# A change to a kernel

A Trainium2 kernel in raw Bass. Each change is traced through the code before it is run; then its result is given, and at the end why.

## The inputs

From the reference program:

~~~python
D_MODEL = 1024
BATCH = 1
SEQ = 128
DEPTH = 2
DEC_BATCH = 1
DEC_SEQ = 256
PAST_LEN = 128
GRID_W = 64
HEAD_DIM = 64
N_Q_HEADS = 8
N_KV_HEADS = 2
GROUP = N_Q_HEADS // N_KV_HEADS
ATT_W = N_Q_HEADS * HEAD_DIM
KV_W = N_KV_HEADS * HEAD_DIM
N_FREQ = HEAD_DIM // 4
ROPE_THETA = 10000.0
CONV_W = 512
POOL_W = 512
POOL_SIZES = (2, 4, 8, 16)
POOL_GROUPS = 4
POOL_GC = POOL_W // POOL_GROUPS
N_BRANCH = 4
BRANCH_W = 512
D_FF = -(-(8 * D_MODEL) // (3 * 256)) * 256
BLOCK = 128
WINDOW = 128
EPS = 1e-6
NEG = -1e30
kernel_name = "hybrid_diffusion_prefix_trunk_step"
_drawn_inputs = setup_inputs
def setup_inputs(seed: int = 0) -> dict:
    key = jax.random.key(seed)
    ks = jax.random.split(key, 32)
    n = lambda k, s, sc: jax.random.normal(k, s, jnp.float32) * sc
    n_in = 2 * ATT_W + 4 * KV_W + 3 * CONV_W + POOL_W + N_BRANCH * D_MODEL
    cshape = (DEC_BATCH, DEPTH, PAST_LEN, N_KV_HEADS, HEAD_DIM)
    return {
        'x_prompt': n(ks[0], (BATCH, SEQ, D_MODEL), 1.0),
        'x_sample': n(ks[1], (DEC_BATCH, DEC_SEQ, D_MODEL), 1.0),
        'cache_k_attn': n(ks[2], cshape, 1.0),
        'cache_v_attn': n(ks[3], cshape, 1.0),
        'cache_k_win': n(ks[4], cshape, 1.0),
        'cache_v_win': n(ks[5], cshape, 1.0),
        'c': n(ks[6], (DEC_BATCH, D_MODEL), 1.0),
        'c_ctx': n(ks[7], (D_MODEL,), 1.0),
        'w_mod': n(ks[8], (DEPTH, D_MODEL, 6 * D_MODEL), 0.5 * D_MODEL ** -0.5),
        'b_mod': n(ks[9], (DEPTH, 6 * D_MODEL), 0.01),
        'g_mix': 1.0 + n(ks[10], (DEPTH, D_MODEL), 0.02),
        'g_ffn': 1.0 + n(ks[11], (DEPTH, D_MODEL), 0.02),
        'w_in': n(ks[12], (DEPTH, D_MODEL, n_in), D_MODEL ** -0.5),
        'gq_attn': 1.0 + n(ks[13], (DEPTH, HEAD_DIM), 0.02),
        'gk_attn': 1.0 + n(ks[14], (DEPTH, HEAD_DIM), 0.02),
        'gq_win': 1.0 + n(ks[15], (DEPTH, HEAD_DIM), 0.02),
        'gk_win': 1.0 + n(ks[16], (DEPTH, HEAD_DIM), 0.02),
        'sink_win': n(ks[17], (DEPTH, N_Q_HEADS), 0.5),
        'conv_w': n(ks[18], (DEPTH, 3, CONV_W), 3 ** -0.5),
        'pool_w': n(ks[19], (DEPTH, POOL_GROUPS, POOL_GC, POOL_GC), POOL_GC ** -0.5),
        'pool_scale': 1.0 + n(ks[20], (DEPTH, POOL_W), 0.1),
        'w_branch': n(ks[21], (DEPTH, N_BRANCH, BRANCH_W, D_MODEL), BRANCH_W ** -0.5),
        'w_out': n(ks[22], (DEPTH, D_MODEL, D_MODEL), D_MODEL ** -0.5),
        'w_gate_up': n(ks[23], (DEPTH, D_MODEL, 2 * D_FF), D_MODEL ** -0.5),
        'w_down': n(ks[24], (DEPTH, D_FF, D_MODEL), D_FF ** -0.5),
    }
def setup_inputs(seed=0):
    import zlib
    import numpy as np
    out = dict(_drawn_inputs(seed))
    spreads = {}
    factors = {'cache_k_attn': 6.536,
     'cache_v_attn': 5.238,
     'cache_k_win': 5.266,
     'cache_v_win': 4.307,
     'b_mod': 3.164,
     'g_mix': 2.835,
     'g_ffn': 7.342,
     'gq_attn': 8.0,
     'gk_attn': 2.848,
     'gq_win': 8.0,
     'gk_win': 2.725,
     'sink_win': 8.0,
     'pool_scale': 2.87}
    for name, (base, spread) in spreads.items():
        noise = np.random.default_rng([zlib.crc32(name.encode()), seed]).standard_normal(out[name].shape)
        drawn = base * np.exp(spread * noise) if base else spread * noise
        out[name] = __import__('jax').numpy.asarray(drawn.astype(out[name].dtype))
    for name, factor in factors.items():
        out[name] = (out[name] * factor).astype(out[name].dtype)
    return out
~~~

## The kernel

This version passes the check below. Parts that the changes do not touch are left out, as marked.

~~~python
from contextlib import ExitStack
import numpy as np
import concourse.bass as bass
import concourse.mybir as mybir
P = 128
F32 = mybir.dt.float32
F32R = mybir.dt.float32r
ALU = mybir.AluOpType
ACT = mybir.ActivationFunctionType
AXX = mybir.AxisListType.X
DEPTH = 2
D = 1024
DC = D // P
T_LAT, T_CTX = 256, 128
T = T_LAT + T_CTX
TT = T // P
PAST = 128
HD = 64
# ... lines 19 to 23 left out
CW = 512
CC = CW // P
# ... lines 26 to 28 left out
EPS = 1e-6
NEG = -1e30
SCALE = HD ** -0.5
# ... lines 32 to 37 left out
RING = 4
# ... lines 39 to 76 left out
def plan():
    units, slab_of = [], []
    def add(kind, indices, K, slab):
# ... lines 80 to 89 left out
        for kind, c0 in (("u", C_U), ("gb", C_GB), ("gc", C_GC), ("pv", C_PV)):
# ... lines 91 to 102 left out
    for s in range(4):
        k0 = 0
        for q, K in enumerate((6, 6, 5, 5)):
            add("down", (2 * s, 2 * s + 1), K, ("down", s, k0, K))
            for u in units[-2:]:
                u.update(k0=k0, first=q == 0, last=q == 3)
            k0 += K
    base = {}
    for n, u in enumerate(units):
        base.setdefault(u["kind"], n)
    U = len(units)
# ... lines 114 to 134 stand in the diff
        if k % 2 == 0:
            j = k // 2
            now += [("probsT", j - 1)] if 0 < j <= 24 else []
            now += [("scores", j)] if j < 24 else []
        else:
            j = (k - 1) // 2
            now += [("attn", j - 1)] if j >= 1 else []
            now += [("scale", j)] if j < 24 else []
        steps.append(now)
    n_attn = range(P0, base["gate"] + 32)
    weight = sum(units[n]["K"] for n in n_attn)
# ... lines 146 to 153 left out
    for x, at in enumerate((3, 5, 8, 10, 12, 14)):
# ... lines 155 to 166 left out
UNITS, SLABS, HOOKS, BASE, LAST_UNIT = plan()
U, S = len(UNITS), len(SLABS)
# ... lines 169 to 173 left out
    def __init__(self, sem, per_layer, before=0, step=1):
        self.sem, self.per_layer, self.before, self.step = sem, per_layer, before, step
    def __call__(self, l, k):
        return self.sem, (l * self.per_layer + (k + self.before + 1)) * self.step
class Steps:
    def __init__(self, sem, sizes, name):
        self.sem, self.sizes, self.name = sem, sizes, name
        self.offset, self.n, self.marks = 0, 0, []
    def made(self, instruction):
        instruction.then_inc(self.sem, 1)
        self.n += 1
        return self.sem, self.offset + self.n
# ... lines 186 to 193 left out
def program(nc, io, sizes):
    with ExitStack() as ctx:
        base = (nc.sbuf_base + 63) // 64 * 64
        top = base
        def place(name, shape, dt=F32, at=None):
            nonlocal top
            size = 4 * int(np.prod(shape[1:]))
            size = (size + 31) // 32 * 32
            if at is None:
                at, top = top, top + size
            place.end = at + size
            return nc.alloc_sbuf_tensor_at(name, shape, dt, offset=at)
# ... lines 206 to 211 left out
        G = top
        f_hi = place("f_hi", [P, FC, T], F32R)
        f_lo = place("f_lo", [P, FC, T], F32R)
        br_hi = place("br_hi", [P, 16, T], F32R, at=G)
        br_lo = place("br_lo", [P, 16, T], F32R, at=G + 16 * T * 4)
        Z = G + 2 * 16 * T * 4
        merged = place("merged", [P, DC, T], at=Z)
        gate_t = place("gate_t", [P, 4, T], at=Z + DC * T * 4)
        assert place.end <= top
        Q1, Q2 = G + 8 * T * 4, G + 24 * T * 4
        q_sq = place("q_sq", [P, 2, T], at=Q1)
        q_raw = place("q_raw", [P, 3, T], at=place.end)
        q_rot = place("q_rot", [P, T_LAT], at=place.end)
        pw = place("pw", [P, CC, P], at=place.end)
        assert place.end <= Q1 + 8 * T * 4
        v_t = place("v_t", [P, 2, T], at=Q2)
        q_mix = place("q_mix", [P, 2, T], at=place.end)
        k_past = place("k_past", [P, 2, KVW], at=place.end)
        k_out = place("k_out", [P, 2, KVW], at=place.end)
# ... lines 231 to 243 stand in the diff
        tok = place("tok", [P, TT, D], at=G)
        vec_raw = place("vec_raw", [NV, DEPTH, P], at=G + TT * D * 4)
        c_raw = place("c_raw", [2 * DC, P], at=place.end)
        start_w = place("start_w", [P, 4, SLAB], at=place.end)
        assert place.end <= Z
# ... lines 249 to 251 left out
        x_acc = place("x_acc", [P, T], at=place.end)
        keys = place("keys", [P, 2, PAST + T])
        vals = place("vals", [P, 2, 1 + TT, KVW])
        A0 = top
        prob = place("prob", [P, 2, 2, PAST + T_LAT])
# ... lines 257 to 261 left out
        ff_f = place("ff_f", [P, 2, T], at=place.end)
        assert place.end <= top
# ... lines 264 to 270 left out
        mod_row = place("mod_row", [P, 2, 2 * P])
        sink = place("sink", [P, DEPTH, NQ])
# ... lines 273 to 281 stand in the diff
        def psum(name, shape):
            return ctx.enter_context(nc.psum_tensor(name, shape, F32))
        bank = psum("bank", [P, RING, 512])
        sc = psum("sc", [P, 2, 512])
        tr = psum("tr", [P, 2, 512])
        def signal(name, per_layer, before=0, step=1):
            return Signal(ctx.enter_context(nc.semaphore(name)), per_layer, before, step)
        slab_in = [signal(f"slab_in{s}", S // RING, step=32) for s in range(RING)]
        start_in = [signal(f"start_in{s}", 0, step=32) for s in range(6)]
        mod_in = [signal(f"mod_in{s}", (10, 6)[s], step=32) for s in range(2)]
        next_in = signal("next_in", 8, step=32)
        unit_done = signal("unit_done", U, before=RING)
# ... lines 294 to 300 stand in the diff
        scores = signal("scores", 24)
        probs_turned = signal("probs_turned", 24)
# ... lines 303 to 307 left out
        pooled = signal("pooled", 4)
# ... lines 309 to 332 left out
        lo_ready = signal("lo_ready", U, before=8)
        vec_ready = signal("vec_ready", 1)
        x_ms_ready = signal("x_ms_ready", 2)
        x_normed = signal("x_normed", 16)
# ... lines 337 to 343 stand in the diff
        attn_ready = signal("attn_ready", 24)
        mod_ready = signal("mod_ready", 16)
        next_ready = signal("next_ready", 8, before=8)
        gain_ready = signal("gain_ready", 2)
        conv_ready = signal("conv_ready", 4)
        conv_split = signal("conv_split", 4)
        pool_ready = signal("pool_ready", 4)
        pool_split = signal("pool_split", 4)
# ... lines 352 to 358 left out
        dve_step = ctx.enter_context(nc.semaphore("dve_step"))
        x_rs_ready = signal("x_rs_ready", 2)
        q_rs_ready = signal("q_rs_ready", 10)
        x_summed = signal("x_summed", 16, before=8)
        pads_zeroed = signal("pads_zeroed", 2)
        pool_step = ctx.enter_context(nc.semaphore("pool_step"))
# ... lines 365 to 373 left out
        def load_vector(engine, k):
            rows = [
                (V_BMOD, 48, io["b_mod"]), (V_GMIX, 8, io["g_mix"]), (V_GFFN, 8, io["g_ffn"]),
                (V_CONV, 12, io["conv_w"]), (V_PSC, 4, io["pool_scale"]),
            ]
            if k < 5:
                r, n, src = rows[k]
                src = src.rearrange("l a (k p) -> (a k) l p", p=P) if k == 3 else src.rearrange("l (k p) -> k l p", p=P)
                engine.dma_start(vec_raw[r:r + n, :, :], src).then_inc(vectors_in.sem, 16)
            elif k < 9:
                g = k - 5
                src = io[("gq_attn", "gk_attn", "gq_win", "gk_win")[g]].unsqueeze(1).unsqueeze(0)
                engine.dma_start(vec_raw[V_GAIN + g:V_GAIN + g + 1, :, :].rearrange("a l (r c) -> a l r c", r=2),
                                 src.broadcast_to([1, DEPTH, 2, HD])).then_inc(vectors_in.sem, 16)
            else:
                src = io["sink_win"].rearrange("l h -> (l h)").unsqueeze(0)
                engine.dma_start(sink[:, :, :].rearrange("p l h -> p (l h)"), src.broadcast_to([P, DEPTH * NQ]))\
                    .then_inc(vectors_in.sem, 16)
# ... lines 392 to 397 left out
        def run_hooks(engine, l, n, it, hook, takes):
            hooks = HOOKS[n]
# ... lines 400 to 407 left out
        def load_mod(engine, w, l, columns, done):
            src = io["w_mod"][l].rearrange("(k p) c -> p k c", p=P)
            to = w.rearrange("p (k c) -> p k c", k=DC)
            for k in (slice(4, 8), slice(0, 4)):
                engine.dma_start(to[:, k, :], src[:, k, columns]).then_inc(done, 16)
# ... lines 413 to 421 left out
        def _(sp):
            def slab(l, s, it=0, per=0):
                slot = s % RING
                before, wrap = (s - RING) % S, U if s < RING else 0
                sp.wait_ge(*lo_ready(l, LAST_UNIT[before] - wrap + it * (2 * per)))
                dst, done = raw[:, slot, :], slab_in[slot].sem
                def load(to, rows):
                    sp.dma_start(to, rows).then_inc(done, 16)
                def columns(w, c0, n=256, K=DC, r0=0):
                    to = dst[:, 0:K * n].rearrange("p (k c) -> p k c", k=K)
# ... lines 432 to 435 left out
                if what[0] == "in":
                    c0 = bass.ds(what[1] + it * (2 * D), 256) if per else what[1]
                    w = io["w_in"][l].rearrange("(k p) c -> p k c", p=P)
                    to = dst.rearrange("p (k c) -> p k c", k=DC)
# ... lines 440 to 442 left out
                elif what[0] == "pair":
                    w = io["w_in"][l].rearrange("(k p) c -> p k c", p=P)
                    to = dst.rearrange("p (k g c) -> p k g c", k=DC, g=2)
                    for g in (1, 0):
                        load(to[:, :, g, :], w[:, :, what[1] + 256 * g:what[1] + 256 * g + P])
                elif what[0] in ("branch", "heads"):
                    _, branch, c0 = what
                    to = dst[:, 0:4 * 256].rearrange("p (k c) -> p k c", k=4)
# ... lines 451 to 461 left out
                elif what[0] == "gu":
                    w = io["w_gate_up"][l].rearrange("(k p) c -> p k c", p=P)
                    to = dst.rearrange("p (k c) -> p k c", k=DC)
# ... lines 465 to 482 left out
            with sp.Fori(0, DEPTH) as l:
                for s in range(0, a0):
                    if s == stores:
                        for m, name in enumerate(("attn", "win")):
# ... lines 487 to 489 left out
                            sp.dma_start(io["v_" + name][0, l].rearrange("t h c -> t (h c)"), vals[:, m, TT, :]).then_inc(kv_stored.sem, 16)
# ... lines 491 to 501 left out
            for t in range(TT):
                sp.wait_ge(*evicted(0, 2 * DEPTH + 2 * t + 1))
                to = io["y_sample"][0, P * t:P * t + P, :] if t < 2 else io["y_prompt"][0]
                sp.dma_start(to, tok[:, t, :]).then_inc(y_stored.sem, 16)
            sp.wait_ge(*kv_stored(DEPTH - 1, 0))
            sp.wait_ge(*y_stored(0, TT - 1))
        @block.tensor
        def _(pe):
            def parts(n, k):
                K = UNITS[n]["K"]
# ... lines 512 to 535 left out
            def unit(l, n, it=0, per=0):
                u = UNITS[n]
                pe.wait_ge(*lo_ready(l, n + it * per))
                first, last = u.get("first", True), u.get("last", True)
# ... lines 540 to 543 left out
            def three_units(l, n, chunk_ready):
                for m in range(n, n + 3):
                    pe.wait_ge(*lo_ready(l, m))
# ... lines 547 to 575 left out
            reader = {}
            def claim(b):
                if reader.get(b):
                    pe.wait_ge(*reader[b])
            def hook(l, what, i, it):
                if what == "mod":
# ... lines 582 to 587 left out
                    mod_matmul(sc[:, slot, :], mod_w[:, slot, :], mod_sum.sem)
                elif what == "sel":
                    pe.wait_ge(*mod_row_ready(l, mod_index(i, it)))
                    mod_select(sc[:, i % 2, :], mod_row[:, i % 2, :], mod_col.sem)
# ... lines 592 to 598 left out
                elif what == "stat":
                    pe.wait_ge(*q_copied(l, i))
                    claim(1)
                    pe.matmul(tr[:, 1, 0:T_LAT], const[:, K_PERM:K_PERM + P], q_raw[:, i % 3, LAT], start=True, stop=True)
                    for t in range(TT):
                        ins = pe.matmul(tr[:, 1, T_LAT + 2 * t:T_LAT + 2 * t + 2], q_sq[:, i % 2, P * t:P * t + P],
                                        const[:, K_HEAD:K_HEAD + 2], start=True, stop=True)
                    ins.then_inc(q_stat.sem, 1)
                    reader[1] = q_mixed(l, i)
                elif what == "rnorm":
                    pe.wait_ge(*q_rs_ready(l, i))
                    claim(0)
                    for t in range(TT):
# ... lines 612 to 620 stand in the diff
                    for t in range(TT):
                        ins = pe.transpose(tr[:, 0, P * t:P * t + P], v_t[:, i, P * t:P * t + P], ident)
# ... lines 623 to 629 stand in the diff
                elif what == "cache":
                    pe.wait_ge(*past_in(l, 0))
                    claim(1)
                    pe.transpose(tr[:, 1, 0:P], k_past[:, i, :], ident).then_inc(past_turned.sem, 1)
# ... lines 634 to 640 stand in the diff
                    ks = slice(0, PAST + T_LAT) if t < 2 else slice(PAST + T_LAT, PAST + T)
                    for g in range(2):
                        a = slice(64 * g, 64 * g + 64)
                        ins = pe.matmul(sc[:, g, 0:ks.stop - ks.start], q[a, 4 * m + c, P * t:P * t + P], keys[a, m, ks],
# ... lines 645 to 655 left out
                elif what == "attn":
# ... lines 657 to 661 left out
                    reader[0] = attn_ready(l, i)
                    tiles = (0, 1, 2) if t < 2 else (3,)
                    for b, v in enumerate(tiles):
                        for g in range(2):
                            ins = pe.matmul(tr[64 * g:64 * g + 64, 0, 384:512], vals[:, m, v, 64 * g:64 * g + 64],
                                            prob_t[:, i % 2, g, b, :], start=b == 0, stop=v == tiles[-1])
                    ins.then_inc(attn_out.sem, 1)
# ... lines 669 to 675 stand in the diff
                    ins.then_inc(pooled.sem, 1)
            def after(l, n, it=0):
                run_hooks(pe, l, n, it, hook, ("mod_next", "sel_next"))
            pe.nop().then_inc(unit_done.sem, RING)
            pe.wait_ge(*loaded(0, 2))
            pe.transpose(tr[:, 1, 0:2 * DC], c_raw[:, :], const[0:2 * DC, K_ID:K_ID + 2 * DC]).then_inc(turned.sem, 1)
            pe.wait_ge(*tok_in(0, TT - 1))
            for k in range(DC):
                if k >= RING:
                    pe.wait_ge(*x_ready(0, k - RING - 8))
                for t in range(TT):
# ... lines 687 to 689 left out
            for l in range(DEPTH):
                if l:
                    pe.wait_ge(*evicted(0, 2 * l - 1))
                pe.transpose(tr[:, 0, P * l:P * l + NV], vec_raw[:, l, :], const[0:NV, K_ID:K_ID + NV]).then_inc(turned.sem, 1)
# ... lines 694 to 708 left out
            with pe.Fori(0, DEPTH) as l:
                reader.clear()
# ... lines 711 to 716 left out
                for n in range(3, N_AC):
                    if n == N_G + 4:
# ... lines 719 to 726 stand in the diff
                    for n in range(N_AC, N_AC + 16):
                        if n == N_AC + 4:
# ... lines 729 to 744 left out
                for n in range(N_D, U):
                    if n < N_D + 8 and n % 2 == 0:
                        pe.wait_ge(*ff_split(l, UNITS[n]["k0"] + UNITS[n]["K"] - 1))
                    unit(l, n)
            pe.wait_ge(*x_ready(DEPTH - 1, 15))
            for k in range(2 * TT):
                if k >= RING:
                    pe.wait_ge(*evicted(0, 2 * DEPTH + (k - RING)))
# ... lines 753 to 757 left out
        def _(act):
            def split(l, n, it=0, per=0, spi=0):
                u = UNITS[n]
                s = u["slab"]
                act.wait_ge(*slab_in[s % RING](l, s // RING + it * (spi // RING)))
                act.wait_ge(*unit_done(l, n - RING + it * per))
                to, src = weights_of(n, w_hi)
                act.copy(to, src).then_inc(hi_ready.sem, 1)
            def post(l, n, it=0, per=0):
# ... lines 767 to 782 left out
                act.wait_ge(*unit_done(l, n + it * per))
                if kind == "norm":
# ... lines 785 to 787 left out
                    if i >= 3:
                        act.wait_ge(*q_mixed(l, i - 3))
# ... lines 790 to 792 left out
                elif kind == "u":
                    act.copy(cu[:, i % 2, :], ps).then_inc(conv_in.sem, 1)
                elif kind == "gb":
                    act.copy(cgb[:, i % 2, :], ps).then_inc(conv_in.sem, 1)
                elif kind == "pv":
                    if i == 0:
                        act.wait_ge(*pads_zeroed(l, 1))
                    if i >= 2:
                        act.wait_ge(*pooled(l, i - 2))
                    act.copy(pin[:, i % 2, 16:16 + T_LAT], ps[:, LAT])
# ... lines 803 to 809 stand in the diff
            def square(l, k):
                act.wait_ge(*x_ready(l, k))
                act.wait_ge(*x_summed(l, k - 2))
                act.activation(x_sq[:, k % 2, :], x[:, k % 8, :], ACT.Square).then_inc(x_squared.sem, 1)
            def hook(l, what, i, it):
# ... lines 815 to 822 left out
                elif what == "mod":
# ... lines 824 to 827 left out
                    act.copy(mod_row[:, i % 2, :], sc[:, i % 2, 0:2 * P]).then_inc(mod_row_ready.sem, 1)
# ... lines 829 to 839 left out
                elif what == "kout":
                    act.wait_ge(*k_turned(l, i))
                    act.copy(k_out[:, i, :], tr[:, 1, 0:P]).then_inc(k_out_ready.sem, 1)
                elif what == "cache":
                    act.wait_ge(*past_turned(l, i))
                    act.copy(keys[:, i, 0:PAST], tr[:, 1, 0:P]).then_inc(past_ready.sem, 1)
                elif what == "scores":
                    act.wait_ge(*max_ready(l, i))
# ... lines 848 to 855 stand in the diff
                        act.activation(s_se, s_sd, ACT.Exp).then_inc(sink_exp.sem, 1)
                elif what == "probsT":
# ... lines 858 to 861 left out
                    act.copy(prob_t[:, i % 2, :, 0:nb, :], tr[:, :, 0:P * nb].rearrange("p g (b q) -> p g b q", b=nb))\
                        .then_inc(probs_t_ready.sem, 1)
                elif what == "attn":
                    m, c, t = i // 12, i % 12 // 3, i % 3
                    act.wait_ge(*attn_out(l, i))
                    act.copy(br_hi[:, 8 + 4 * m + c, P * t:P * t + P], tr[:, 0, 384:512]).then_inc(attn_hi.sem, 1)
                elif what == "conv":
                    act.wait_ge(*conv_ready(l, i))
                    act.copy(br_hi[:, i, LAT], cy[:, i % 2, 0:T_LAT])
                    act.copy(br_hi[:, i, CTX], cy[:, i % 2, T_LAT + 1:T + 1]).then_inc(conv_hi.sem, 1)
# ... lines 872 to 878 stand in the diff
                def round_chunk(d):
                    act.wait_ge(*h_full(l, 8 * which + d))
                    act.copy(h_hi[:, d, :], nf[:, d % 4, :]).then_inc(h_hi_ready.sem, 1)
                act.wait_ge(*gain_ready(l, which))
                for d in range(DC):
# ... lines 884 to 886 left out
                    for c, part in enumerate((LAT, CTX)):
                        ins = act.activation(nf[:, d % 4, part], nx[:, d % 4, part], ACT.Identity,
                                             scale=gain[:, which, d, c:c + 1], bias=modc[:, shift + d, c:c + 1])
# ... lines 890 to 893 left out
            def slot(l, n, it=0, per=0, spi=0, ahead=True):
                run_hooks(act, l, n, it, hook, ("load_next", "mod_next"))
                if ahead:
                    split(l, n + LOOKAHEAD, it, per, spi)
                post(l, n, it, per)
# ... lines 899 to 904 stand in the diff
            for k in range(DC):
                act.wait_ge(*x_ready(0, k - 8))
# ... lines 907 to 914 left out
            with act.Fori(0, DEPTH) as l:
# ... lines 916 to 923 left out
                for d in range(DC):
                    act.wait_ge(*merge_done(l, 24 + d))
                    act.mul(br_hi[:, d, :], merged[:, d, :], 0.5).then_inc(merged_hi.sem, 1)
# ... lines 927 to 937 left out
        def _(dve):
            chain = Steps(dve_step, sizes, "dve")
            def split(l, n, it=0, per=0):
                dve.wait_ge(*hi_ready(l, n + it * per))
                to, src = weights_of(n, w_lo)
                hi, _ = weights_of(n, w_hi)
                dve.tensor_tensor(to, src, hi.bitcast(F32), ALU.subtract).then_inc(lo_ready.sem, 1)
            def lo_part(to, x_, hi, scale=None):
                if scale is None:
                    return dve.tensor_tensor(to, x_, hi.bitcast(F32), ALU.subtract)
                return dve.scalar_tensor_tensor(to, x_, scale, hi.bitcast(F32), ALU.mult, ALU.subtract)
# ... lines 949 to 956 left out
            def before_split(l, n, it, per):
                u = UNITS[n]
                kind, i = u["kind"], u["i"]
                ps = bank[:, n % RING, 0:T]
                if kind == "out":
                    dve.wait_ge(*unit_done(l, n))
                    residual(l, n, i)
                elif kind == "down" and u["last"]:
                    dve.wait_ge(*unit_done(l, n))
                    residual(l, n, 8 + i)
                elif kind == "b":
                    dve.wait_ge(*unit_done(l, n + it * per))
                    dve.wait_ge(*ff_made[i % 2])
                    dve.tensor_tensor(ff_f[:, i % 2, :], ff_s[:, i % 2, :], ps, ALU.mult).then_inc(ff_prod.sem, 1)
                elif kind == "gc":
                    dve.wait_ge(*unit_done(l, n))
                    dve.wait_ge(*conv_in(l, 4 * (i // 2) + 3))
                    if i == 0:
                        dve.wait_ge(*pads_zeroed(l, 1))
                    dve.tensor_tensor(cz[:, 1:1 + T_LAT], cu[:, i % 2, LAT], ps[:, LAT], ALU.mult)
                    made["z"] = chain.made(dve.tensor_tensor(cz[:, 2 + T_LAT:2 + T], cu[:, i % 2, CTX], ps[:, CTX], ALU.mult))
                elif kind == "proj":
                    b, d = i // 8, i % 8
                    dve.wait_ge(*unit_done(l, n + it * per))
                    dve.wait_ge(*gate_ready(l, i + it * 8))
                    t = gate_t[:, d % 4, :]
                    if b == 0:
                        dve.scalar_tensor_tensor(merged[:, d, :], t, 1.0, ps, ALU.add, ALU.mult).then_inc(merge_done.sem, 1)
                    else:
                        made["t"] = chain.made(dve.scalar_tensor_tensor(t, t, 1.0, ps, ALU.add, ALU.mult))
            def after_split(l, n, it, per):
# ... lines 988 to 1000 left out
                elif kind == "gc":
                    y, n1 = cy[:, i % 2, :], ZL - 2
                    tap = [vec[:, V_CONV + 4 * r + i:V_CONV + 4 * r + i + 1] for r in range(3)]
                    dve.wait_ge(*made["z"])
# ... lines 1005 to 1014 left out
                    dve.tensor_tensor(y[:, T_LAT + 1:T + 1], y[:, T_LAT + 1:T + 1], cgb[:, i % 2, CTX], ALU.mult)\
                        .then_inc(conv_ready.sem, 1)
# ... lines 1017 to 1038 left out
                elif kind == "proj" and i >= 8:
                    d = i % 8
                    dve.wait_ge(*made["t"])
                    m = merged[:, d, :]
                    dve.tensor_tensor(m, m, gate_t[:, d % 4, :], ALU.add).then_inc(merge_done.sem, 1)
            def mod_columns(c, src, b, done):
                dve.tensor_tensor(modc[:, c, :], src.rearrange("p (y c) -> p y c", c=2),
                                  b.unsqueeze(2).broadcast_to([P, 2, 2]), ALU.add).then_inc(done, 1)
            def hook(l, what, i, it):
                if what == "sel":
                    dve.wait_ge(*mod_col(l, mod_index(i, it)))
                    c = 16 + 2 * i + it * 12 if i < 12 else 40 + it * 2
                    mod_columns(bass.ds(c, 2), sc[:, i % 2, 0:4], vec[:, bass.ds(c, 2)], mod_ready.sem)
# ... lines 1052 to 1056 left out
                elif what == "stat":
                    g = i if i < 2 else (i - 2) // 4
                    gi = V_GAIN + (2 * g + 1 if i < 2 else 2 * g)
                    own, other = vec[:, gi:gi + 1], vec[:, gi + 4:gi + 5]
# ... lines 1061 to 1068 stand in the diff
                                                             const[:, K_COS:K_COS + T_LAT], ALU.mult, ALU.mult))
                    s2 = chain.made(dve.tensor_scalar(mix[:, CTX], q_raw[:, i % 3, CTX], own, None, ALU.mult))
# ... lines 1071 to 1080 stand in the diff
                        .then_inc(v_ready.sem, 1)
                elif what == "scores":
                    m, t = i // 12, i % 3
                    nk = PAST + T_LAT if t < 2 else T_CTX
                    dve.wait_ge(*scores(l, i))
                    if m == 1 and t < 2:
                        at = PAST + P * (1 - t)
                        blk = sc[:, :, at:at + P]
                        mask = const[:, K_MASK + P * t:K_MASK + P * t + P].unsqueeze(1).broadcast_to([P, 2, P])
                        s = chain.made(dve.tensor_tensor(blk, blk, mask, ALU.add))
# ... lines 1091 to 1103 stand in the diff
                    nk = PAST + T_LAT if i % 3 < 2 else T_CTX
                    dve.wait_ge(*exps(l, i))
                    total = s_sum[i % 2]
                    if i >= 12:
                        dve.wait_ge(*sink_exp(l, i - 12))
                        s = chain.made(dve.tensor_tensor(total, total, s_se, ALU.add))
                        dve.wait_ge(*s)
                    s = chain.made(dve.reciprocal(s_r, total))
                    dve.wait_ge(*s)
                    for g in range(2):
                        v = prob[:, i % 2, g, 0:nk]
                        ins = dve.tensor_scalar(v, v, s_r[:, g:g + 1], None, ALU.mult)
                    ins.then_inc(probs_ready.sem, 1)
                elif what == "attn":
# ... lines 1118 to 1122 left out
                    lo_part(br_lo[:, 8 + 4 * m + c, part], tr[:, 0, 384:512], br_hi[:, 8 + 4 * m + c, part])\
                        .then_inc(attn_ready.sem, 1)
                elif what == "conv":
                    dve.wait_ge(*conv_hi(l, i))
                    lo_part(br_lo[:, i, LAT], cy[:, i % 2, 0:T_LAT], br_hi[:, i, LAT])
                    lo_part(br_lo[:, i, CTX], cy[:, i % 2, T_LAT + 1:T + 1], br_hi[:, i, CTX]).then_inc(conv_split.sem, 1)
# ... lines 1129 to 1135 stand in the diff
                dve.tensor_scalar(x_ms, tr[:, 0, 0:TT], EPS, None, ALU.add).then_inc(x_ms_ready.sem, 1)
            def norm(l, which):
                sc_, g_ = (M_SC1, M_SC2)[which], (V_GMIX, V_GFFN)[which]
                dve.wait_ge(*(next_ready(l, -1) if which == 0 else mod_ready(l, 11)))
                dve.scalar_tensor_tensor(gain[:, which, :, :], modc[:, sc_:sc_ + 8, :], 1.0,
                                         vec[:, g_:g_ + 8].unsqueeze(2).broadcast_to([P, DC, 2]), ALU.add, ALU.mult)\
                    .then_inc(gain_ready.sem, 1)
                def low(d):
                    dve.wait_ge(*h_hi_ready(l, 8 * which + d))
                    lo_part(h_lo[:, d, :], nf[:, d % 4, :], h_hi[:, d, :]).then_inc(h_ready.sem, 1)
                dve.wait_ge(*x_bcast(l, which))
                for d in range(DC):
                    if d >= 4:
                        dve.wait_ge(*h_full(l, 8 * which + d - 4))
                    dve.tensor_tensor(nx[:, d % 4, :], x[:, d, :], tr[:, 0, 0:T], ALU.mult).then_inc(x_normed.sem, 1)
                    if d >= 2:
                        low(d - 2)
                low(DC - 2)
# ... lines 1154 to 1162 stand in the diff
            s = chain.made(dve.memset(cond[:, :, :], 0.0))
            dve.wait_ge(*cond_tanh(0, 1))
            s = chain.made(dve.scalar_tensor_tensor(cond_t[:, 0, :], cond_t[:, 0, :], 1.0, cond_t[:, 1, :], ALU.add, ALU.mult))
            dve.wait_ge(*s)
            for c in range(2):
                dve.tensor_scalar(cond[:, :, c], cond_t[:, 0, DC * c:DC * c + DC], 0.5, None, ALU.mult)\
                    .then_inc(cond_ready.sem, 1)
            for k in range(DC):
                dve.wait_ge(*turned(0, 1 + k))
                dve.tensor_copy(x[:, k, :], bank[:, k % RING, 0:T]).then_inc(x_ready.sem, 1)
            for l in range(DEPTH):
                dve.wait_ge(*turned(0, 1 + DC + 2 * l))
                dve.tensor_copy(vec_all[:, l, 0:NV], tr[:, 0, P * l:P * l + NV]).then_inc(evicted.sem, 1)
                dve.wait_ge(*turned(0, 2 + DC + 2 * l))
                dve.tensor_copy(vec_all[:, l, NV:NVX], tr[:, 0, 256 + 4 * l:256 + 4 * l + 4]).then_inc(evicted.sem, 1)
# ... lines 1178 to 1182 left out
            with dve.Fori(0, DEPTH) as l:
# ... lines 1184 to 1200 left out
                for d in range(DC):
                    dve.wait_ge(*merged_hi(l, d))
                    lo_part(br_lo[:, d, :], merged[:, d, :], br_hi[:, d, :], 0.5).then_inc(merged_split.sem, 1)
# ... lines 1204 to 1222 left out
        def _(pool):
            chain = Steps(pool_step, sizes, "pool")
            def add_square(l, k):
# ... lines 1226 to 1228 left out
                if k % 8 == 1:
                    pool.tensor_tensor(x_acc[:, :], x_sq[:, 0, :], x_sq[:, 1, :], ALU.add).then_inc(x_summed.sem, 2)
                    return
                pool.wait_ge(*x_summed(l, k - 1))
                pool.tensor_tensor(x_acc[:, :], x_acc[:, :], x_sq[:, k % 2, :], ALU.add).then_inc(x_summed.sem, 1)
# ... lines 1234 to 1241 stand in the diff
            with pool.Fori(0, DEPTH) as l:
                rms(l, 0)
# ... lines 1244 to 1247 left out
                    pool.dma_start(vals[:, m, 0, :], io["cache_v_" + name][0, l].rearrange("t h c -> t (h c)"))\
                        .then_inc(vals_in.sem, 16)
# ... lines 1250 to 1258 stand in the diff
                        pool.memset(pin[:, :, :], 0.0).then_inc(pads_zeroed.sem, 1)
                for k in range(8):
# ... lines 1261 to 1264 left out
SHAPES_OUT = {
    "y_prompt": (1, T_CTX, D), "y_sample": (1, T_LAT, D),
# ... lines 1267 to 1269 left out
def build(make, shapes, sizes):
    nc = make()
    io = {n: nc.dram_tensor(f"in_{n}", s, F32, kind="ExternalInput").ap() for n, s in shapes.items()}
    io |= {n: nc.dram_tensor(f"out_{n}", s, F32, kind="ExternalOutput").ap() for n, s in SHAPES_OUT.items()}
# ... lines 1274 to 1288 left out
~~~

## The check

Each version is built for the chip and then run in the instruction-level simulator with its race detector on. The run must end, and the outputs must be finite and agree with the reference within bounds. A version can fail by a data race, a semaphore race, a deadlock, NaN or inf, wrong values, a read of memory that it has not written, or a refusal by the build. The simulator fills memory that was never written with NaN and refuses most reads of bytes that still belong to an earlier tile.

## Change 1, to the kernel above

~~~diff
--- before.py
+++ after.py
@@ -114,21 +114,22 @@
     hooks = [[] for _ in range(U)]
     for n, u in enumerate(units[:12]):
         if u["kind"] == "norm":
-            hooks[n + 2].append(("rnorm", u["i"]))
+            if u["i"] < 2:
+                hooks[n + 2].append(("rnorm", u["i"]))
             hooks[n + 1].append(("stat", u["i"]))
         else:
             hooks[n + 1].append(("vt", u["i"]))
-    hooks[4].append(("kout", 0))
-    hooks[6].append(("kout", 1))
-    hooks[7].append(("cache", 0))
-    hooks[9].append(("cache", 1))
+    hooks[4].insert(0, ("kout", 0))
+    hooks[6].insert(0, ("kout", 1))
+    hooks[7].insert(0, ("cache", 0))
+    hooks[9].insert(0, ("cache", 1))
     P0, G0 = base["u"], base["gate"]
     for n in range(P0, G0):
         if units[n]["kind"] == "gc":
             hooks[n + 1].append(("conv", units[n]["i"]))
         if units[n]["kind"] == "pv":
-            hooks[n + 1].append(("pool", units[n]["i"]))
-            hooks[n + 2].append(("poolsplit", units[n]["i"]))
+            hooks[n + 3].append(("pool", units[n]["i"]))
+            hooks[n + 4].append(("poolsplit", units[n]["i"]))
     steps = []
     for k in range(50):
         now = []
@@ -231,13 +232,13 @@
         assert place.end <= Q2 + 8 * T * 4
         ZL = 1 + T_LAT + 1 + T_CTX + 1
         PL = 16 + T_LAT + 16 + T_CTX + 16
-        cu = place("cu", [P, 2, T], at=Z)
-        cgb = place("cgb", [P, 2, T], at=place.end)
+        pin = place("pin", [P, 2, PL], at=Z)
+        ps_a = place("ps_a", [P, PL], at=place.end)
+        ps_b = place("ps_b", [P, PL], at=place.end)
         cz = place("cz", [P, ZL], at=place.end)
         cy = place("cy", [P, 2, ZL - 1], at=place.end)
-        pin = place("pin", [P, 2, PL], at=place.end)
-        ps_a = place("ps_a", [P, PL], at=place.end)
-        ps_b = place("ps_b", [P, PL], at=place.end)
+        cu = place("cu", [P, 2, T], at=place.end)
+        cgb = place("cgb", [P, 2, T], at=place.end)
         assert place.end <= top, (place.end, top)
         nx = place("nx", [P, 4, T], at=Z)
         nf = place("nf", [P, 4, T], at=place.end)
@@ -273,9 +274,10 @@
         nsink = place("nsink", [P, NQ])
         st = place("st", [P, 64])
         exponent = place("exponent", [P, 1])
+        q_rs = place("q_rs", [P, 10, 2 * TT])
         assert top <= nc.sbuf_usable_end, (top, nc.sbuf_usable_end)
         x_ms, x_rs = st[:, 0:3], st[:, 4:7]
-        q_ms, q_rs = [st[:, 8 + 8 * i:14 + 8 * i] for i in range(2)], [st[:, 24 + 8 * i:30 + 8 * i] for i in range(2)]
+        q_ms = [st[:, 8 + 8 * i:14 + 8 * i] for i in range(2)]
         s_max, s_nm, s_sum = st[:, 40:42], [st[:, 42 + 2 * i:44 + 2 * i] for i in range(2)], [st[:, 46 + 2 * i:48 + 2 * i] for i in range(2)]
         s_sd, s_se, s_r = st[:, 50:52], st[:, 52:54], st[:, 54:56]
         ident = const[:, K_ID:K_ID + P]
@@ -294,7 +296,7 @@
         x_stat = signal("x_stat", 2)
         x_bcast = signal("x_bcast", 2)
         q_stat = signal("q_stat", 10)
-        q_bcast = signal("q_bcast", 10)
+        q_bcast = signal("q_bcast", 2)
         v_turned = signal("v_turned", 2)
         k_turned = signal("k_turned", 2)
         past_turned = signal("past_turned", 2)
@@ -337,7 +339,7 @@
         h_ready = signal("h_ready", 16)
         q_ms_ready = signal("q_ms_ready", 10)
         q_mixed = signal("q_mixed", 10)
-        qk_ready = signal("qk_ready", 10)
+        k_ready = signal("k_ready", 2)
         v_ready = signal("v_ready", 2)
         max_ready = signal("max_ready", 24)
         probs_ready = signal("probs_ready", 24)
@@ -612,9 +614,9 @@
                         for g in range(2):
                             c = 2 * t + g
                             ins = pe.matmul(tr[64 * g:64 * g + 64, 0, P * t:P * t + P],
-                                            q_rs[i % 2][:, c:c + 1].broadcast_to([P, 64]), ident, start=True, stop=True)
+                                            q_rs[:, i, c:c + 1].broadcast_to([P, 64]), ident, start=True, stop=True)
                     ins.then_inc(q_bcast.sem, 1)
-                    reader[0] = qk_ready(l, i)
+                    reader[0] = k_ready(l, i)
                 elif what == "vt":
                     pe.wait_ge(*v_copied(l, i))
                     claim(0)
@@ -623,7 +625,7 @@
                     ins.then_inc(v_turned.sem, 1)
                     reader[0] = v_ready(l, i)
                 elif what == "kout":
-                    pe.wait_ge(*qk_ready(l, i))
+                    pe.wait_ge(*k_ready(l, i))
                     claim(1)
                     pe.transpose(tr[:, 1, 0:P], keys[:, i, PAST + T_LAT:PAST + T], ident).then_inc(k_turned.sem, 1)
                     reader[1] = k_out_ready(l, i)
@@ -634,7 +636,8 @@
                     reader[1] = past_ready(l, i)
                 elif what == "scores":
                     m, c, t = i // 12, i % 12 // 3, i % 3
-                    pe.wait_ge(*qk_ready(l, 2 + 4 * m + c))
+                    pe.wait_ge(*q_mixed(l, 2 + 4 * m + c))
+                    pe.wait_ge(*k_ready(l, m))
                     pe.wait_ge(*past_ready(l, m))
                     if i:
                         pe.wait_ge(*exps(l, i - 1))
@@ -669,7 +672,8 @@
                 elif what == "pool":
                     pe.wait_ge(*pool_ready(l, i))
                     pe.wait_ge(*pw_in(l, 0))
-                    n = BASE["pv"] + 8 * (i // 2) + i % 2
+                    n = BASE["pv"] + 8 * (i // 2) + i % 2 + 1
+                    pe.wait_ge(*lo_ready(l, n + 4))
                     for to, at in ((LAT, 16), (CTX, 32 + T_LAT)):
                         ins = pe.matmul(bank[:, n % RING, to], pw[:, i, :], pin[:, i % 2, at:at + to.stop - to.start],
                                         start=True, stop=True)
@@ -719,8 +723,8 @@
                         pe.wait_ge(*conv_split(l, CC - 1))
                     if n == N_G + 16 + 4:
                         pe.wait_ge(*pool_split(l, CC - 1))
-                    if UNITS[n - 4]["kind"] == "pv" and n >= 4:
-                        pe.wait_ge(*pool_split(l, UNITS[n - 4]["i"]))
+                    if n >= 5 and UNITS[n - 5]["kind"] == "pv":
+                        pe.wait_ge(*pool_split(l, UNITS[n - 5]["i"]))
                     unit(l, n)
                     after(l, n)
                 with pe.Fori(0, 2) as it:
@@ -803,7 +807,7 @@
                     act.copy(pin[:, i % 2, 32 + T_LAT:32 + T], ps[:, CTX]).then_inc(pool_in.sem, 1)
                 elif kind == "gate":
                     if n == N_G:
-                        act.wait_ge(*pooled(l, CC - 1))
+                        act.wait_ge(*conv_ready(l, CC - 1))
                     act.activation(gate_t[:, i % 4, :], ps, ACT.Tanh, scale=0.5).then_inc(gate_ready.sem, 1)
                 elif kind == "a":
                     act.activation(ff_t[:, i % 2, :], ps, ACT.Tanh, scale=0.5).then_inc(ff_tanh.sem, 1)
@@ -848,8 +852,10 @@
                     if i >= 2:
                         act.wait_ge(*probs_turned(l, i - 2))
                     nk = PAST + T_LAT if i % 3 < 2 else T_CTX
+                    c = 2 + 4 * (i // 12) + i % 12 // 3
                     for g in range(2):
-                        ins = act.activation(prob[:, i % 2, g, 0:nk], sc[:, g, 0:nk], ACT.Exp, scale=SCALE,
+                        r = 2 * (i % 3) + g
+                        ins = act.activation(prob[:, i % 2, g, 0:nk], sc[:, g, 0:nk], ACT.Exp, scale=q_rs[:, c, r:r + 1],
                                              bias=s_nm[i % 2][:, g:g + 1], accum_out=s_sum[i % 2][:, g:g + 1])
                     ins.then_inc(exps.sem, 1)
                     if i >= 12:
@@ -872,7 +878,7 @@
                 elif what == "poolsplit":
                     act.wait_ge(*pooled(l, i))
                     n = BASE["pv"] + 8 * (i // 2) + i % 2
-                    act.activation(br_hi[:, 4 + i, :], bank[:, n % RING, 0:T], ACT.Identity,
+                    act.activation(br_hi[:, 4 + i, :], bank[:, (n + 1) % RING, 0:T], ACT.Identity,
                                    scale=vec[:, V_PSC + i:V_PSC + i + 1]).then_inc(pool_hi.sem, 1)
             def norm(l, which):
                 shift = (M_SH1, M_SH2)[which]
@@ -899,6 +905,8 @@
             for t in range(TT):
                 rows = io["x_sample"][0, P * t:P * t + P, :] if t < 2 else io["x_prompt"][0]
                 act.dma_start(tok[:, t, :], rows).then_inc(tok_in.sem, 16)
+            for k in range(10):
+                load_vector(act, k)
             act.wait_ge(*turned(0, 0))
             act.activation(cond_t[:, 0, :], tr[:, 1, 0:2 * DC], ACT.Tanh, scale=0.5).then_inc(cond_tanh.sem, 1)
             act.copy(cond_t[:, 1, :], tr[:, 1, 0:2 * DC]).then_inc(cond_tanh.sem, 1)
@@ -1061,8 +1069,12 @@
                     dve.wait_ge(*q_stat(l, i))
                     if i >= 2:
                         dve.wait_ge(*q_rs_ready(l, i - 2))
-                    dve.tensor_scalar(q_ms[i % 2], tr[:, 1, T_LAT:T_LAT + 6], EPS, None, ALU.add).then_inc(q_ms_ready.sem, 1)
-                    mix = q_mix[:, i % 2, :]
+                    ms = tr[:, 1, T_LAT:T_LAT + 6]
+                    if i < 2:
+                        dve.tensor_scalar(q_ms[i % 2], ms, EPS, None, ALU.add).then_inc(q_ms_ready.sem, 1)
+                    else:
+                        dve.tensor_scalar(q_ms[i % 2], ms, EPS, SCALE ** -2, ALU.add, ALU.mult).then_inc(q_ms_ready.sem, 1)
+                    mix = q_mix[:, i % 2, :] if i < 2 else q[:, i - 2, :]
                     s = chain.made(dve.scalar_tensor_tensor(q_rot[:, :], tr[:, 1, 0:T_LAT], other, const[:, K_SIN:K_SIN + T_LAT],
                                                             ALU.mult, ALU.mult))
                     s2 = chain.made(dve.scalar_tensor_tensor(mix[:, LAT], q_raw[:, i % 3, LAT], own,
@@ -1071,10 +1083,10 @@
                     dve.wait_ge(*s2)
                     dve.tensor_tensor(mix[:, LAT], mix[:, LAT], q_rot[:, :], ALU.add).then_inc(q_mixed.sem, 1)
                 elif what == "rnorm":
-                    to = keys[:, i, PAST:PAST + T] if i < 2 else q[:, i - 2, :]
+                    to = keys[:, i, PAST:PAST + T]
                     dve.wait_ge(*q_bcast(l, i))
                     dve.wait_ge(*q_mixed(l, i))
-                    dve.tensor_tensor(to, q_mix[:, i % 2, :], tr[:, 0, 0:T], ALU.mult).then_inc(qk_ready.sem, 1)
+                    dve.tensor_tensor(to, q_mix[:, i % 2, :], tr[:, 0, 0:T], ALU.mult).then_inc(k_ready.sem, 1)
                 elif what == "vt":
                     dve.wait_ge(*v_turned(l, i))
                     dve.tensor_copy(vals[:, i, 1:1 + TT, :], tr[:, 0, 0:T].rearrange("p (t c) -> p t c", c=P))\
@@ -1091,13 +1103,16 @@
                         dve.wait_ge(*s)
                     s = chain.made(dve.reduce_max(s_max, sc[:, :, 0:nk], AXX))
                     dve.wait_ge(*s)
-                    nm = s_nm[i % 2]
+                    nm, c = s_nm[i % 2], i % 12 // 3
+                    rs = q_rs[:, 2 + 4 * m + c, 2 * t:2 * t + 2]
+                    dve.wait_ge(*q_rs_ready(l, 2 + 4 * m + c))
+                    top_ = dve.scalar_tensor_tensor(nm, s_max, -1.0, rs, ALU.mult, ALU.mult)
                     if m == 0:
-                        dve.tensor_scalar(nm, s_max, -SCALE, None, ALU.mult).then_inc(max_ready.sem, 1)
+                        top_.then_inc(max_ready.sem, 1)
                     else:
-                        c = i % 12 // 3
                         two = nsink[:, c:c + 5:4]
-                        s = chain.made(dve.scalar_tensor_tensor(nm, s_max, -SCALE, two, ALU.mult, ALU.min))
+                        dve.wait_ge(*chain.made(top_))
+                        s = chain.made(dve.tensor_tensor(nm, nm, two, ALU.min))
                         dve.wait_ge(*s)
                         dve.tensor_tensor(s_sd, nm, two, ALU.subtract).then_inc(max_ready.sem, 1)
                 elif what == "scale":
@@ -1129,7 +1144,7 @@
                 elif what == "poolsplit":
                     n = BASE["pv"] + 8 * (i // 2) + i % 2
                     dve.wait_ge(*pool_hi(l, i))
-                    lo_part(br_lo[:, 4 + i, :], bank[:, n % RING, 0:T], br_hi[:, 4 + i, :],
+                    lo_part(br_lo[:, 4 + i, :], bank[:, (n + 1) % RING, 0:T], br_hi[:, 4 + i, :],
                             vec[:, V_PSC + i:V_PSC + i + 1]).then_inc(pool_split.sem, 1)
             def mean_square(l, which):
                 dve.wait_ge(*x_stat(l, which))
@@ -1154,9 +1169,13 @@
                 low(DC - 1)
             def slot(l, n, it=0, per=0, ahead=True):
                 run_hooks(dve, l, n, it, hook, ("sel_next",))
-                before_split(l, n, it, per)
+                first = UNITS[n]["kind"] in ("out", "down")
+                if first:
+                    before_split(l, n, it, per)
                 if ahead:
                     split(l, n + LOOKAHEAD, it, per)
+                if not first:
+                    before_split(l, n, it, per)
                 after_split(l, n, it, per)
             made, ff_made = {}, {}
             dve.nop().then_inc(lo_ready.sem, 8)
@@ -1234,8 +1253,6 @@
             def rms(l, which):
                 pool.wait_ge(*x_ms_ready(l, which))
                 pool.tensor_tensor(x_rs, x_ms, exponent[:, 0:1].broadcast_to([P, TT]), ALU.pow).then_inc(x_rs_ready.sem, 1)
-            for k in range(10):
-                load_vector(pool, k)
             pool.wait_ge(*chain.made(pool.memset(exponent[:, :], -0.5)))
             for k in range(DC):
                 add_square(0, k - 8)
@@ -1250,9 +1267,7 @@
                 pool.dma_start(pw[:, :, :], io["pool_w"][l].rearrange("g c e -> c g e")).then_inc(pw_in.sem, 16)
                 for i in range(10):
                     pool.wait_ge(*q_ms_ready(l, i))
-                    if i >= 2:
-                        pool.wait_ge(*q_bcast(l, i - 2))
-                    pool.tensor_tensor(q_rs[i % 2], q_ms[i % 2], exponent[:, 0:1].broadcast_to([P, 2 * TT]), ALU.pow)\
+                    pool.tensor_tensor(q_rs[:, i, :], q_ms[i % 2], exponent[:, 0:1].broadcast_to([P, 2 * TT]), ALU.pow)\
                         .then_inc(q_rs_ready.sem, 1)
                     if i == 0:
                         pool.memset(cz[:, :], 0.0).then_inc(pads_zeroed.sem, 1)
~~~

### Trace

1. Hunks in order.
- plan(): "rnorm" only for i < 2; kout and cache go to the front of hooks 4, 6, 7, 9; pool moves to n+3 and poolsplit to n+4.
- Overlay at Z reordered: pin, ps_a, ps_b, cz, cy, cu, cgb.
- q_rs becomes its own [P,10,6] tensor; q_ms stays in st.
- q_bcast is 2 per layer; qk_ready becomes k_ready, 2 per layer.
- PE: rnorm source and reader[0]; kout wait; scores waits on q_mixed and k_ready; pool uses the next bank and waits lo_ready; the unit guard becomes n-5.
- ACT: the first gate waits conv_ready(3); Exp takes scale from q_rs; poolsplit reads the next bank; load_vector runs on ACT.
- DVE: stat folds SCALE**-2 and writes q directly; rnorm only for keys; the maximum is scaled by q_rs; poolsplit bank; split moves ahead of before_split except for "out" and "down".
- Pool: vector loads and the q_bcast wait are gone.

2. Counts. PE raises q_bcast only in rnorm, i = 0, 1, so 2 per layer. DVE waits `q_bcast(l, i)` with the same i. k_ready has two increments, in rnorm. q_mixed is raised in every stat, 10 per layer. Layer 1 thresholds are 2+i+1 for q_bcast and 10+i+1 for q_mixed. All agree.

3. Does kout at the front wait for an rnorm later in the same list? kout 0 at slot 4 needs k_ready(0), set in slot n+2 of its norm unit. The unit order is in lines left out. It would fail only if key 0 were unit 2 or later, or key 1 unit 4 or later. The left-out order leaves this slightly open. If keys and values alternate as units 0 to 3, rnorm 0 is in slot 2 and rnorm 1 in slot 4; kout 0 at 4 then comes after rnorm 0, and kout 1 at 6 after both. For bank 1, kout does `claim(1)` and sets reader[1] to k_out_ready, so a following stat waits for the ACT copy.

4. Softmax algebra. For queries, DVE writes (ms + EPS) * 64 and Pool takes the power -0.5, giving SCALE / sqrt(ms + EPS). The stat matmul puts tokens of tile t on partitions and heads in columns 2t, 2t+1. Exp reads `r = 2 * (i % 3) + g` and c = 2 + 4*(i//12) + i%12//3. For i = 0: c 2, r 0, 1. For i = 13: m 1, c 6, t 1, r 2, 3. For i = 23: c 9, r 4, 5. PE's scores use q chunk 4m + c at tile t, which matches. The scale is positive, so maximum then scale equals scale then maximum. The mask -1e30 is scaled down but still gives exp 0. The sink path forms min(nm, -sink) as before, then nm - two. Values agree.

5. Are the operands ordered? s_max is waited through its chain step. In m = 1 `dve.wait_ge(*chain.made(top_))` precedes the in-place min, and another wait precedes the subtract; the Trainium skill's VectorE page says such same-engine reads do need a semaphore, and they have one. DVE waits `q_rs_ready(l, 2 + 4 * m + c)`; ACT reads q_rs after max_ready, which follows it. A [P,1] scale and a [P,1] bias are legal pointer operands of ACTIVATE. s_nm is rewritten at i after scores(i), which PE issued after exps(i-1).

6. q_rs reuse. Pool writes slot i once per layer. Layer 1's write waits on q_ms_ready, raised by DVE after it had waited for every exps of layer 0 in "scale"; the bcast reads of slots 0 and 1 were waited for in rnorm. q_ms[i%2] is guarded by `q_rs_ready(l, i - 2)`. The removed wait guarded only the old two-slot q_rs. Growth is 240 bytes.

7. Direct q write. Stat writes LAT, then CTX, waits s2 (the CTX step, the later one), then adds in place and raises q_mixed. PE waits q_mixed(2+4m+c) and k_ready(m). The query bytes in layer 1 are overwritten after layer 0's scores were consumed by DVE. The placement of q is left out; its write moves only one slot earlier, while h stays live for later units both before and after.

8. Overlay bytes from Z: pin 0–3456, ps_a –5184, ps_b –6912, cz –8480, cy –11584, cu –14656, cgb –17728. merged is 0–12288, gate_t 12288–18432. gate_t overlaps only cu and cgb. Both are last read by DVE in gc 3, whose final multiply by cgb raises conv_ready(3); ACT waits exactly that at N_G. merged[0] now covers pin. DVE writes it after unit_done of the first proj, four units after gate 0, and PE starts that unit only after `pool_split` of pv 3, later than the pool matmul. cy is last read at conv 3, covered by conv_split at N_G + 4. Pool's memsets of cz and pin now fall on nf and nx; they follow q_ms_ready(l,0), hence units fed by all of h_ready, hence every ACT read of nx and DVE read of nf. cu and cgb land on nf's tail and, at a guess, x_acc-type buffers, but ACT writes them only after the norm units. Closed.

9. Pool banks. With 12 units, then groups of 8, pv units are 18, 19, 26, 27 and gate 0 is 28. pool 0 runs after unit 21 in bank 19%4 = 3 and waits lo_ready(23). pool 3 runs after unit 30 in bank 28%4 = 0 and waits lo_ready(32). Does lo_ready(m) mean that bank m%4 has been read? LOOKAHEAD is left out; PE's loop starting at 3 after three_units fits 3. Then ACT makes hi_ready(32) in slot 29, after post(28), the tanh that reads bank 0. The next user of bank 3 is unit 23, guarded by n-5 = 18; of bank 0, unit 32, guarded by 27. Poolsplit on ACT then DVE is ordered by pool_hi, so no two engines share the bank.

10. Can that wait deadlock? PE in hooks(30) needs lo_ready(32), made by DVE in slot 29, before its hooks of slot 30. Unit 32 needs pool_split(3), made in slot 31 hooks, which need pooled(3) after unit 30 and DVE slots up to 30, fed by unit 30. Unit 31 needs pool_split(2) from slot 30. No cycle. ACT's `pooled(l, i - 2)` at unit 26 is met by the hook after unit 21.

11. DVE reorder. Slot n now splits n+3 and then reads bank n. Unit n+4's lo_ready comes from slot n+1, after that read, so PE cannot overwrite it. Correcting a possible gap: with a lookahead of 4 this would race, but ACT already splits before post, so the existing ACT readers would race too. The split itself waits hi_ready(n+3), which ACT gives at the start of its slot n once unit n-1 is done, so nothing circular arises. "gc" and "proj" still wait on made["z"] and made["t"] in after_split.

12. load_vector on ACT. Ten plain fp32 DMAs, no cast, increments of 16, all still issued before ACT's first wait. Rows are contiguous runs of 64 or 128, and source broadcasts are allowed by the Trainium skill's DMA page. The total on vectors_in is unchanged.

13. Weighing. No certain fault appears. The riskiest new access is the pool matmul into the neighbour's bank, closed by `pe.wait_ge(*lo_ready(l, n + 4))` and the n-5 guard. The residual risk is in the left-out LOOKAHEAD, unit order and placement of q. The forecast is a pass.

Verdict before the run: it passes the check (chance of passing: 84 in 100).

### Result

The version passed the check.

## Why change 1 passed

A near version failed with a data race:

~~~text
RaceCondition: Single-core race (core 0)
READ(q_rs_106) without proper synchronization with prior op WRITE(q_rs_106) which is Pool instruction #30, but this READ is only synchronized with Pool instructions through #29.
Prior Instruction I-10016 :  PL TensorTensor wait:S[q_ms_ready]>=R[Pool_tmp_10013] out=[dt.float32@q_rs_106_set+48:[[60, 128], [1, 6]]] in=[dt.float32@st_104_set+8:[[64, 128], [1, 6]], dt.float32@exponent_105_set:[[1, 128], [0, 6]]] op=AluOpType.pow  update:S[q_rs_ready]++1
[cut]
~~~

From that version to this one:

~~~diff
--- before.py
+++ after.py
@@ -1106,4 +1106,5 @@
                     nm, c = s_nm[i % 2], i % 12 // 3
                     rs = q_rs[:, 2 + 4 * m + c, 2 * t:2 * t + 2]
+                    dve.wait_ge(*q_rs_ready(l, 2 + 4 * m + c))
                     top_ = dve.scalar_tensor_tensor(nm, s_max, -1.0, rs, ALU.mult, ALU.mult)
                     if m == 0:
~~~

The new read most exposed to a break is in DVE "scores": `top_` takes `rs = q_rs[:, 2 + 4 * m + c, 2 * t:2 * t + 2]`, bytes that Pool writes. Before the change a query's `q_rs` reached scores through PE's broadcast and `qk_ready`. Now q is written in "stat", and `q_mixed` says nothing of Pool's power. The line that orders the read is `dve.wait_ge(*q_rs_ready(l, 2 + 4 * m + c))`. ACT's Exp reads the same columns as `scale` after `max_ready`, so it inherits that order.

The near version differs by that one wait. Its message names Pool's write at `q_rs_106_set+48`; at 6 elements per index that is index 8, so m = 1, c = 2, first used by scores 18. The other DVE wait, `q_rs_ready(l, i - 2)` in "stat", ends at i = 9 with index 7. This fits "only synchronized with Pool instructions through #29" against write #30. The message is cut before the reader; `top_` is likely, as ACT gets there only after DVE.

The rule comes from the message: a read must be properly synchronized with the prior write, here by a semaphore wait. The overview page says likewise that engines synchronize only through semaphores. Whether the near version would read stale values on a chip was not run.

The trace in hindsight. The forecast was right. Step 5 decided it, quoting the `q_rs_ready` wait and following it to ACT through `max_ready`. Step 13 ranked the pool matmul as riskiest instead; its guards recount correctly.

Step 12 is false in "Rows are contiguous runs of 64 or 128": `load_vector` with k = 9 loads `sink_win`, a run of `DEPTH * NQ` = 16 elements. Nothing depends on it. Step 6 is also off in "Growth is 240 bytes": that is the size of `q_rs`, but `place` rounds sizes up to a multiple of 32, so `top` grows by 256 bytes. Nothing depends on that either.

Steps 3, 9 and 11 rested on left-out unit order and `LOOKAHEAD`, step 7 on the placement of q, and step 8 on "x_acc-type buffers", a wrong guess at unseen placements. The pass settles for the checker that none of these races or deadlocks. It settles nothing about the chip.

To carry over. When a change lets an engine read another engine's result directly instead of through a third engine's product, find what orders the read for the highest index read: a wait on that producer's semaphore, or on a signal that follows such a wait, as `max_ready` does here. An older wait that trails by two covers all but the last entries.
